# A change to a kernel

A Trainium2 kernel in Tile. Each change is traced through the code before it is run; then its result is given, and at the end why.

## The inputs

From the reference program:

~~~python
D_MODEL = 1024
BATCH = 1
SEQ = 256
DEPTH = 2
DEC_BATCH = 1
DEC_SEQ = 32
PAST_LEN = 256
CHUNK = 64
N_META = 16
WINDOW = 128
WINDOW_CHUNKS = WINDOW // CHUNK
SWA_CACHE = min(WINDOW, PAST_LEN)
ATTN_HEADS = 8
ATTN_KV_HEADS = 2
HEAD_DIM = 64
GROUP = ATTN_HEADS // ATTN_KV_HEADS
ATTN_SCALE = HEAD_DIM ** -0.5
RET_HEADS = 8
RET_DK = 64
RET_DV = 64
ATTN_WIDTH = ATTN_HEADS * HEAD_DIM
KV_WIDTH = ATTN_KV_HEADS * HEAD_DIM
RET_QK_WIDTH = RET_HEADS * RET_DK
RET_V_WIDTH = RET_HEADS * RET_DV
MIX_WIDTH = ATTN_WIDTH + RET_V_WIDTH
IN_WIDTH = ATTN_WIDTH + 2 * KV_WIDTH + 2 * RET_QK_WIDTH + 2 * RET_V_WIDTH
SPLIT_POINTS = (ATTN_WIDTH,
                ATTN_WIDTH + KV_WIDTH,
                ATTN_WIDTH + 2 * KV_WIDTH,
                ATTN_WIDTH + 2 * KV_WIDTH + RET_QK_WIDTH,
                ATTN_WIDTH + 2 * KV_WIDTH + 2 * RET_QK_WIDTH,
                ATTN_WIDTH + 2 * KV_WIDTH + 2 * RET_QK_WIDTH + RET_V_WIDTH)
D_FF = 2816
ROPE_BASE = 10000.0
def setup_inputs(seed: int = 0) -> dict:
    key = jax.random.key(seed)
    ks = jax.random.split(key, 20)
    def nrm(k, shape, scale):
        return scale * jax.random.normal(k, shape, jnp.float32)
    def gain(k, shape):
        return 1.0 + 0.1 * jax.random.normal(k, shape, jnp.float32)
    return {
        'x_prompt': nrm(ks[0], (BATCH, SEQ, D_MODEL), 1.0),
        'x_sample': nrm(ks[1], (DEC_BATCH, DEC_SEQ, D_MODEL), 1.0),
        'cache_swa_k': nrm(ks[2], (DEPTH, DEC_BATCH, SWA_CACHE, ATTN_KV_HEADS, HEAD_DIM), 1.0),
        'cache_swa_v': nrm(ks[3], (DEPTH, DEC_BATCH, SWA_CACHE, ATTN_KV_HEADS, HEAD_DIM), 1.0),
        'state_ret': nrm(ks[4], (DEPTH, DEC_BATCH, RET_HEADS, RET_DK, RET_DV), 1.0),
        'meta_tokens': nrm(ks[5], (N_META, D_MODEL), 1.0),
        'w_in': nrm(ks[6], (DEPTH, D_MODEL, IN_WIDTH), D_MODEL ** -0.5),
        'w_out': nrm(ks[7], (DEPTH, MIX_WIDTH, D_MODEL), MIX_WIDTH ** -0.5),
        'attn_sinks': nrm(ks[8], (DEPTH, ATTN_HEADS), 0.5),
        'ffn1_w_in': nrm(ks[9], (DEPTH, D_MODEL, 2 * D_FF), D_MODEL ** -0.5),
        'ffn1_w_out': nrm(ks[10], (DEPTH, D_FF, D_MODEL), D_FF ** -0.5),
        'ffn2_w_in': nrm(ks[11], (DEPTH, D_MODEL, 2 * D_FF), D_MODEL ** -0.5),
        'ffn2_w_out': nrm(ks[12], (DEPTH, D_FF, D_MODEL), D_FF ** -0.5),
        'norm_ffn1_pre': gain(ks[13], (DEPTH, D_MODEL)),
        'norm_ffn1_post': gain(ks[14], (DEPTH, D_MODEL)),
        'norm_mix_pre': gain(ks[15], (DEPTH, D_MODEL)),
        'norm_mix_post': gain(ks[16], (DEPTH, D_MODEL)),
        'norm_ffn2_pre': gain(ks[17], (DEPTH, D_MODEL)),
        'norm_ffn2_post': gain(ks[18], (DEPTH, D_MODEL)),
        'final_norm': gain(ks[19], (D_MODEL,)),
    }
def setup_inputs(seed=0):
    import zlib
    import numpy as np
    out = dict(_drawn_inputs(seed))
    spreads = {}
    factors = {'attn_sinks': 8.0}
    for name, (base, spread) in spreads.items():
        noise = np.random.default_rng([zlib.crc32(name.encode()), seed]).standard_normal(out[name].shape)
        drawn = base * np.exp(spread * noise) if base else spread * noise
        out[name] = __import__('jax').numpy.asarray(drawn.astype(out[name].dtype))
    for name, factor in factors.items():
        out[name] = (out[name] * factor).astype(out[name].dtype)
    return out
~~~

## The kernel

This version passes the check below. Parts that the changes do not touch are left out, as marked.

~~~python
from contextlib import ExitStack
import numpy as np
import concourse.bass as bass
import concourse.tile as tile
from concourse import mybir
from concourse._compat import with_exitstack
F32 = mybir.dt.float32
F32R = mybir.dt.float32r
ACTF = mybir.ActivationFunctionType
ALU = mybir.AluOpType
AXX = mybir.AxisListType.X
P = 128
DM = 1024
KD = DM // P
DEPTH = 2
NMETA = 16
# ... lines 17 to 19 left out
N = NMETA + SEQ + DEC
# ... lines 21 to 25 left out
HD = 64
# ... lines 27 to 33 left out
BUFS = 10
AHEAD = 8
# ... lines 36 to 48 left out
D_TRANS = 6500
D_PV = 9300
KT = 10500
VT = 8500
ROT = 1550
RVT = 4938
RSTART = (2612, 1550)
R_PAIR = 3100
R_OUT = 5040
# ... lines 58 to 64 stand in the diff
    f = 10000.0 ** (-np.arange(HD // 2, dtype=np.float64) / (HD // 2))
    fr = np.tile(f, 4)
    sgn = np.where(np.arange(P) % HD < HD // 2, 1.0, -1.0)
    ang = fr[:, None] * pos[None, :]
    rot = np.stack([np.cos(ang), sgn[:, None] * np.sin(ang)], 1)
    lg = np.log1p(-np.exp2(-5.0 - np.arange(H, dtype=np.float64)))
    j = np.arange(P)[:, None]
    dec = np.zeros((P, H, 320))
    i = np.arange(SA)[None, :]
    key = np.arange(N - P, N)[:, None]
    qi = np.arange(256, N)[None, :]
    same = ((key >= 256) & (key < SA) & (qi < SA)) | ((key >= SA) & (qi >= SA))
    for h in range(H):
        dec[:, h, 48:] = np.where(i >= j, np.exp(lg[h] * np.maximum(i - j, 0)), 0.0) / 8.0
        dec[:, h, :48] = np.where(same & (qi >= key), np.exp(lg[h] * np.maximum(qi - key, 0)), 0.0) / 8.0
# ... lines 80 to 83 left out
    kt = N - P + t
    kdec[:, 2] = np.where((kt >= 256) & (kt < SA), np.exp(lg[None, :] * np.maximum(SA - kt, 0)), 0.0)
    kdec[:, 3] = np.where(kt >= SA, np.exp(lg[None, :] * np.maximum(N - kt, 0)), 0.0)
    hp = np.repeat(np.arange(H).reshape(4, 2), HD, axis=1).reshape(4, P).T
    gq = np.exp(lg[hp][:, :, None] * np.arange(DEC)[None, None, :]) / 8.0
    fin = np.zeros((P, 8))
    fin[:, 0], fin[:, 1] = np.cos(fr * TEND), -sgn * np.sin(fr * TEND)
    fin[:, 2], fin[:, 3] = np.cos(fr * DEC), -sgn * np.sin(fr * DEC)
    fin[:, 4:8] = np.exp(lg[hp] * DEC)
    blk = np.kron(np.eye(2), np.ones((HD, HD)))
    c = {"ident": np.eye(P), "rot": rot, "dec": dec, "kdec": kdec, "gq": gq, "fin": fin, "blk": blk}
    return {k: np.ascontiguousarray(v.astype(np.float32)) for k, v in c.items()}
@with_exitstack
def tile_hybrid_step(ctx, tc, I, O):
    nc = tc.nc
    PE, ACT, DVE, POOL, SP = nc.tensor, nc.scalar, nc.vector, nc.gpsimd, nc.sync
    const = ctx.enter_context(tc.tile_pool(name="const", bufs=1))
    wp = ctx.enter_context(tc.tile_pool(name="wp", bufs=1))
    ap = ctx.enter_context(tc.tile_pool(name="ap", bufs=1))
    ps = ctx.enter_context(tc.tile_pool(name="ps", bufs=8, space=bass.MemoryType.PSUM))
    ctx.enter_context(tc.manual_schedule())
    def bank():
        return ps.tile([P, 512], F32, tag="bk", name="bk")
    chunks = []
    def ch_ffn_in(w):
        v = w.rearrange("(k p) (s c) -> p k s c", p=P, s=2)
        for g in range(KF // 2):
            for kk in range(KD // 2):
                chunks.append((v[:, 2 * kk:2 * kk + 2, :, g * 256:(g + 1) * 256], dict(k=2, s=2)))
    def ch_cols(w, c0, nk):
        v = w.rearrange("(k p) c -> p k c", p=P)
        for kk in range(nk // 2):
            chunks.append((v[:, 2 * kk:2 * kk + 2, c0:c0 + 512], dict(k=2)))
    def ch_pair(w, c0):
        v = w.rearrange("(k p) c -> p k c", p=P)
        for kk in range(KD // 4):
            chunks.append((v[:, 4 * kk:4 * kk + 4, c0:c0 + 256], dict(k=4)))
    def ch_qkv(w):
# ... lines 122 to 141 stand in the diff
            r = wp.tile([P, 1024], F32, tag="raw", bufs=RAWS, name="raw")
            if "s" in dims:
                v = r.rearrange("p (k s c) -> p k s c", **dims)
                for k in range(2):
                    SP.dma_start(out=v[:, k], in_=src[:, k])
                    if st["dma"] == 0 and k == 0:
                        between()
            else:
                SP.dma_start(out=r.rearrange("p (k c) -> p k c", **dims), in_=src)
            raws[st["dma"]] = r
            st["dma"] += 1
    def split_one():
        i = st["split"]
# ... lines 155 to 162 stand in the diff
            eng.tensor_copy(hi, r)
        DVE.tensor_tensor(out=lo, in0=r, in1=hi.bitcast(F32), op=ALU.subtract)
        split[i] = (hi, lo)
        if i % 2:
            raws.pop(i // 2)
# ... lines 168 to 174 stand in the diff
        i = st["use"]
        st["use"] += 1
        while st["split"] <= i:
            split_one()
        return split.pop(i)
    threads = {"a": [], "r": []}
    clock = [0.0]
    later = []
    A, R = threads["a"], threads["r"]
    def tick(ns):
        clock[0] += ns
        advance()
        while later and later[0][0] <= clock[0]:
            later.pop(0)[1]()
        for nm, q in threads.items():
            while q and clock[0] >= q[0][1]:
                f, _, free = q.pop(0)
                f()
                if not free:
                    break
    def flush():
        while later:
            later.pop(0)[1]()
        while threads["a"] or threads["r"]:
            for q in threads.values():
                if q:
                    q.pop(0)[0]()
    def mm3(out, w, c, xh, xl, first, last, part=(0, 1)):
        hi, lo = w
        a, b = hi[:, c * P:(c + 1) * P], lo[:, c * P:(c + 1) * P]
        if 0 in part:
            PE.matmul(out=out, lhsT=a, rhs=xh, start=first, stop=False)
            PE.matmul(out=out, lhsT=b, rhs=xh, start=False, stop=False)
        if 1 in part:
            PE.matmul(out=out, lhsT=a, rhs=xl, start=False, stop=last)
    def group4(nk, xh, xl, n, order, done, tail=2, lead=1):
        bk = [bank() for _ in range(4)]
        ws = [piece() for _ in range(lead)]
        for part in range(2):
            for k in range(lead):
                for m in range(4):
                    mm3(bk[m][:, :n], ws[k], m, xh(k), xl(k), k == 0, False, (part,))
                st["free"] += part
                if lead > 1 or part:
                    tick(1550 if lead == 1 else 1033 - 516 * part)
        for k in range(lead, nk - tail):
# ... lines 221 to 223 left out
            st["free"] += 1
            tick(1550)
        ws = [piece() for _ in range(tail)]
        st["last"] = ws[-1][0], xh(nk - 1), n
        for i, m in enumerate(order):
# ... lines 229 to 232 left out
            if i == 3:
                st["free"] += tail
# ... lines 235 to 240 left out
    def group2(xh, xl, n, done):
        bk = [bank() for _ in range(2)]
        for k in range(6):
# ... lines 244 to 247 left out
            st["free"] += k % 2
            tick(775)
        w = piece()
        for m in range(2):
# ... lines 252 to 254 left out
            st["free"] += m
            tick(775)
    def cload(name, shape, eng=ACT):
        t = const.tile(shape, F32, name="c_" + name)
# ... lines 259 to 267 left out
    start = ExitStack()
    xin = start.enter_context(tc.tile_pool(name="xin", bufs=1, side="right", reuse_waits="tile"))
# ... lines 270 to 275 left out
    POOL.dma_start(out=xtok[0][0:NMETA], in_=I["meta_tokens"])
    POOL.dma_start(out=xtok[2][NMETA:TT[2][1]], in_=I["x_sample"][0])
# ... lines 278 to 285 left out
    def x_in(hf, w=(0, 0, 0)):
        for t, (t0, tn) in enumerate(TT):
# ... lines 288 to 295 left out
            dst = x[:, 4 * hf:4 * hf + 4, t0:t0 + tn]
# ... lines 297 to 333 left out
    def late_loads():
        for i, nm in enumerate(["norm_ffn1_post", "norm_mix_pre", "norm_mix_post", "norm_ffn2_pre", "norm_ffn2_post"]):
            POOL.dma_start(out=gr5[16 * i:16 * i + 16], in_=I[nm].rearrange("l (k p) -> (l k) p", p=P))
        for t, nm in ((rot, "rot"), (kdec, "kdec"), (gqt, "gq"), (fint, "fin"), (blk, "blk")):
            POOL.dma_start(out=t, in_=I[nm])
        for j in range(2):
            POOL.dma_start(out=sinkp[64 * j:64 * j + 64], in_=sink_ap(2 * j, [[0, 64], [8, DEPTH], [4, 2], [1, 2]]))
        for b, h0 in enumerate((0, 2, 1, 3)):
            POOL.dma_start(out=sinks[32 * b:32 * b + 32], in_=sink_ap(h0, [[0, 32], [8, DEPTH], [4, 2]]))
            POOL.dma_start(out=sinkm[16 * b:16 * b + 16], in_=sink_ap(h0, [[0, 16], [4, 2]]))
        for l in range(DEPTH):
            for nm in "kv":
                POOL.dma_start(out=O["sample_swa_" + nm][l, 0, 0:P - DEC], in_=I["cache_swa_" + nm][l, 0, DEC:P])
        for a, b in ((nsinkp, sinkp), (nsinks, sinks), (nsinkm[0:64], sinkm[0:64])):
            POOL.tensor_scalar(out=a, in0=b, scalar1=-1.0, scalar2=None, op0=ALU.mult)
    def acts(n, dt=F32R):
        return [ap.tile([P, N], dt, tag="act", bufs=2 * KD, name="act") for _ in range(n)]
# ... lines 351 to 355 left out
    def stat_sq(k, acc, first, eng=POOL):
        sq = acc if k == first else ap.tile([P, N], F32, tag="sq", bufs=2, name="sq")
# ... lines 358 to 360 left out
    def small(name, tag=None, bufs=1):
        return ap.tile([P, N], F32, tag=tag or name, bufs=bufs, name=name)
    def pre_norm(pre, prev):
# ... lines 364 to 366 left out
        if prev:
            lo0 = prev.first(ua)
            for k in range(1, KD + 1):
                if k < KD:
                    prev.step(k)
# ... lines 372 to 378 left out
                if k > 1:
                    stat_sq(k - 1, acc, 1, DVE if k > KA else POOL)
                if k == R0:
                    prev.residual0()
            stat_sq(0, acc, 1, DVE)
        else:
# ... lines 385 to 388 left out
            def rest():
                x_in(1)
                start.close()
# ... lines 392 to 394 left out
            later.append((X2, rest))
            for k in range(4, KD):
                later.append((X2 + PREP * (k - 3), lambda k=k: prep(k)))
            for k in range(KD):
                later.append((X2 + SQ0 + SQD * k, lambda k=k: stat_sq(k, acc, 0)))
            later.sort(key=lambda e: e[0])
        st["cap"] = st["use"] + (11 if prev else CAP0)
        def stats():
            b = bank()
            PE.matmul(out=b[:, T0:N], lhsT=ones, rhs=acc[:, T0:], start=True, stop=True)
            sd = small("sd")
            if prev is None:
                ACT.activation(out=sd[:, T0:], in_=b[:, T0:N], func=ACTF.Sqrt, scale=1.0 / DM, bias=epst)
            else:
                DVE.scalar_tensor_tensor(out=sd[:, T0:], in0=b[:, T0:N], scalar=1.0 / DM, in1=prev.se[:, T0:], op0=ALU.mult,
                                         op1=ALU.add)
                ACT.activation(out=sd[:, T0:], in_=sd[:, T0:], func=ACTF.Sqrt)
            DVE.reciprocal(out=rb[:, T0:], in_=sd[:, T0:])
            st["cap"] = 1 << 30
        return (lambda k: ua[k][:, T0:]), (lambda k: ua[KD + k][:, T0:]), rb, stats
    T0 = 0
    class Post:
        def __init__(self, post, nxt):
# ... lines 418 to 421 left out
            self.last = None
        def done0(self, m, bk):
            y = bk[m][:, :N - T0]
            sq = ap.tile([P, N], F32, tag="sq", bufs=2, name="sq") if m else self.acc
            ACT.activation(out=sq[:, T0:], in_=y, func=ACTF.Square)
            DVE.tensor_scalar(out=self.yg[m][:, T0:], in0=y, scalar1=gain(*self.post, 4 + m), scalar2=None, op0=ALU.mult)
            if m:
                POOL.tensor_tensor(out=self.acc[:, T0:], in0=self.acc[:, T0:], in1=sq[:, T0:], op=ALU.add)
        def done1(self, m, bk):
            self.bk = bk
            if m == 0 and self.nxt:
                self.xg = small("xg", tag="sd")
                POOL.tensor_scalar(out=self.xg[:, T0:], in0=x[:, 0, T0:], scalar1=gain(*self.nxt, 0), scalar2=None,
                                   op0=ALU.mult)
            y = bk[m][:, :N - T0]
            sq = ap.tile([P, N], F32, tag="sq", bufs=2, name="sq")
# ... lines 438 to 440 left out
            else:
                self.last = sq
        def finish(self):
            b = bank()
            PE.matmul(out=b[:, T0:N], lhsT=ones, rhs=self.acc[:, T0:], start=True, stop=False)
            PE.matmul(out=b[:, T0:N], lhsT=ones, rhs=self.last[:, T0:], start=False, stop=True)
# ... lines 447 to 451 left out
        def first(self, ua):
# ... lines 453 to 456 left out
            for j in range(1, KD):
                POOL.tensor_tensor(out=x[:, j, T0:], in0=x[:, j, T0:], in1=self.s[:, T0:], op=ALU.mult)
            DVE.scalar_tensor_tensor(out=ua[0][:, T0:], in0=y, scalar=gg, in1=t, op0=ALU.mult, op1=ALU.add)
            def lo():
                DVE.scalar_tensor_tensor(out=t, in0=y, scalar=gg, in1=t, op0=ALU.mult, op1=ALU.add)
                DVE.tensor_tensor(out=ua[KD][:, T0:], in0=t, in1=ua[0][:, T0:].bitcast(F32), op=ALU.subtract)
            return lo
# ... lines 464 to 467 left out
        def step(self, k):
            if k < 4:
                DVE.scalar_tensor_tensor(out=x[:, k, T0:], in0=self.bk[k][:, :N - T0], scalar=gain(*self.post, k),
                                         in1=x[:, k, T0:], op0=ALU.mult, op1=ALU.add)
            else:
                DVE.tensor_tensor(out=x[:, k, T0:], in0=x[:, k, T0:], in1=self.yg[k - 4][:, T0:], op=ALU.add)
            if k == KD - 1:
                ACT.activation(out=self.se[:, T0:], in_=self.s[:, T0:], func=ACTF.Square, scale=EPS ** 0.5)
# ... lines 476 to 483 stand in the diff
        if after:
            after()
        n = N - T0
        with tc.tile_pool(name="ffn", bufs=1, reuse_waits="tile") as fp:
# ... lines 488 to 496 stand in the diff
                DVE.tensor_tensor(out=tg[:, T0:], in0=bk[j][:, :n], in1=rb[:, T0:], op=ALU.mult)
                ACT.activation(out=sg[:, T0:], in_=tg[:, T0:], func=ACTF.Silu)
                DVE.tensor_tensor(out=tu[:, T0:], in0=bk[2 + j][:, :n], in1=rb[:, T0:], op=ALU.mult)
                DVE.tensor_tensor(out=tu[:, T0:], in0=tu[:, T0:], in1=sg[:, T0:], op=ALU.mult)
                ACT.activation(out=hh[a][:, T0:], in_=tu[:, T0:], func=ACTF.Copy)
                DVE.tensor_tensor(out=hl[a][:, T0:], in0=tu[:, T0:], in1=hh[a][:, T0:].bitcast(F32), op=ALU.subtract)
            def done(g):
                def f(m, bk):
                    if g and m >= 2:
                        pair(g, m - 2, bk)
                    if g == 0 and m == 1 and prev:
                        stats()
# ... lines 509 to 514 stand in the diff
                        pair(0, j, bk)
                if g == 2 and prev and last:
                    prev.unscale()
                if g == 2 and not prev:
                    late_loads()
                if g == 4 and not prev:
                    late_gains()
                if last and 4 <= g < 10:
                    fin.x_in(*divmod(g - 4, 2))
# ... lines 524 to 529 stand in the diff
            ACT.preload_act_table(ACTF.Sqrt)
            if not last:
                group4(KF, hx, lx, n, range(4), p.done1)
                p.finish()
                hold(*st["last"])
            else:
                fin.p = p
                later.append((clock[0] + 3000, fin.y_in))
                group4(KF, hx, lx, n, range(4), fin.done1, TAILF)
                fin.finish()
        return p
    class Final:
        TN = 96
        def start(self, fp):
            self.fp = fp
            self.gf = fp.tile([P, DM], F32, name="gf")
            SP.dma_start(out=self.gf, in_=bass.AP(tensor=I["final_norm"].tensor, offset=0, ap=[[0, P], [1, DM]]))
            self.xt = fp.tile([P, 3, DM], F32, name="xtm")
            self.xg = fp.tile([P, 3, DM], F32, name="xgm")
            self.sq = fp.tile([P, DM], F32, name="sqm")
            self.yt = fp.tile([P, 3, 512], F32, name="ytm")
            self.sm = fp.tile([P, 5, 4], F32, name="smm")
            self.tb = {}
# ... lines 553 to 578 left out
        def finish(self):
            n, sm, p = self.TN, self.sm, self.p
            self.tr(2)
            sb = bank()
            for i, a in enumerate((p.acc, p.last)):
                for t in range(3):
                    PE.matmul(out=sb[0:n, 4 * i + t:4 * i + t + 1], lhsT=a[:, self.tok(t)], rhs=ones[:, 0:1], start=True,
                              stop=True)
            self.tr(3)
            v, s, q, w, r2 = (sm[0:n, i, 0:3] for i in range(5))
            DVE.tensor_copy(s, sb[0:n, 0:3])
            DVE.tensor_tensor(out=v, in0=sb[0:n, 4:7], in1=s, op=ALU.add)
            ACT.activation(out=v, in_=v, func=ACTF.Sqrt, scale=1.0 / DM, bias=epst[0:n])
            DVE.reciprocal(out=v, in_=v)
            for t in range(3):
# ... lines 594 to 600 left out
                if t == 1:
                    POOL.tensor_tensor(out=self.xg[0:n, t], in0=xt, in1=self.gf[0:n], op=ALU.mult)
# ... lines 603 to 612 left out
                    SP.dma_start(out=O["y_prompt"][0, a:a + n], in_=xg)
                else:
                    SP.dma_start(out=O["y_prompt"][0, a:SEQ], in_=xg[0:SEQ - a])
                    ACT.dma_start(out=O["y_sample"][0], in_=xg[SEQ - a:n])
    fin = Final()
    def mixer(l, prev):
        nonlocal T0
        lastl = l == DEPTH - 1
        t0 = NMETA if lastl else 0
# ... lines 622 to 629 stand in the diff
        for d in range(2):
            SP.dma_start(out=ck[:, :, d], in_=I["cache_swa_k"][l, 0])
        cv = tl("cv", [P, 2, HD])
        SP.dma_start(out=cv, in_=I["cache_swa_v"][l, 0])
        s0 = tl("s0", [P, 4, HD])
        SP.dma_start(out=s0, in_=I["state_ret"][l, 0].rearrange("(q two) d e -> (two d) q e", two=2))
        qr = tl("qr", [P, 4, N])
        qa = tl("qa", [P, 2, 4, 2, CH])
        qs = tl("qs", [P, 2, 2, DEC])
        qm = None if lastl else tl("qm", [P, 2, 2, NMETA])
        at = [tl(f"at{i}", [P, 464]) for i in range(4)]
        kr = tl("kr", [P, 4, N])
        vt = tl("vt", [P, 3, 4 * P])
        qg = tl("qg", [P, 4, 2, DEC])
        POOL.memset(qg, 0.0)
        cr = tl("cr", [P, 2, N])
        kd = tl("kd", [P, 2, N])
        kc = tl("kc", [P, 2, P])
        vpc = {nm: tl("vp" + nm, [P, P]) for nm in VP}
        ah, al = tl("ah", [P, 4, N], F32R), tl("al", [P, 4, N], F32R)
        mh, ml = [ah[:, k] for k in range(4)], [al[:, k] for k in range(4)]
        def rot_tables():
# ... lines 652 to 660 stand in the diff
                y = bk[m][:, :N - c]
                DVE.tensor_tensor(out=t2[:, m], in0=y, in1=cr[:, 1, c:], op=ALU.mult)
                DVE.tensor_tensor(out=t1[:, m], in0=y, in1=cr[:, 0, c:], op=ALU.mult)
            for q in range(4):
                o = q ^ 1
                SP.dma_start(out=t3[32 * q:32 * q + 32], in_=t2[32 * o:32 * o + 32])
            def add():
                POOL.tensor_tensor(out=dst[:, 2 * i:2 * i + 2, c:], in0=t1, in1=t3, op=ALU.add)
            return add
        held = {}
        def done_rot(i, dst):
            def f(m, bk):
                if m == 1:
                    later.append((clock[0] + ROT, rotate(bk, i, dst)))
            return f
        k2 = tl("k2", [P, 4, 4, 2, HD])
        def k_trans(p):
            b = bank()
            for t, o in enumerate((0, P, N - P)):
                PE.transpose(out=b[:, t * P:(t + 1) * P], in_=kr[:, p, o:o + P], identity=ident)
            src = b[:, 0:3 * P].rearrange("p (t h d) -> p t h d", t=3, h=2)
            for i, n, dst in ((0, 3, 0), (2, 1, 3)):
                kx = kdec[:, dst:dst + n, 2 * p:2 * p + 2].rearrange("p t (h o) -> p t h o", o=1).to_broadcast([P, n, 2, HD])
                DVE.tensor_tensor(out=k2[:, p, dst:dst + n], in0=src[:, i:i + n], in1=kx, op=ALU.mult)
        def states(b, heads):
            for h in range(H)[heads]:
                p, par = divmod(h, 2)
                s = slice(64 * par, 64 * par + 64)
                for t in range(4):
                    c = (p + 4 * (t == 3)) * HD
# ... lines 691 to 700 stand in the diff
            POOL.tensor_tensor(out=stt[:, 1], in0=s0, in1=stt[:, 1], op=ALU.add)
            for w in range(2):
                POOL.tensor_scalar(out=sb[:, w], in0=stt[:, w], scalar1=fint[:, 2 * w + 1:2 * w + 2], scalar2=None, op0=ALU.mult)
                POOL.tensor_scalar(out=sa[:, w], in0=stt[:, w], scalar1=fint[:, 2 * w:2 * w + 1], scalar2=None, op0=ALU.mult)
            for q in range(4):
                o = q ^ 1
                SP.dma_start(out=sc[32 * q:32 * q + 32], in_=sb[32 * o:32 * o + 32])
            POOL.tensor_tensor(out=sa, in0=sa, in1=sc, op=ALU.add)
            for w, o in enumerate(("prompt_ret", "sample_ret")):
# ... lines 710 to 716 stand in the diff
                    b = bank()
                    for t, o in enumerate((0, P, N - P)):
                        PE.transpose(out=b[:, t * P:(t + 1) * P], in_=zr[:, o:o + P], identity=ident)
                    ACT.activation(out=vt[:, :, p * P:(p + 1) * P],
                                   in_=b[:, 0:3 * P].rearrange("p (t c) -> p t c", t=3), func=ACTF.Copy)
                R.append((tr, clock[0] + RVT, False))
                if m == 1:
                    queue_ret(i)
            return f
        def ret_scores(p):
            bs = [bank() for _ in range(2)]
            for o, k0, q0, q1 in ((t0, 0, t0, SA), (SA, P, P, SA), (416, N - P, 256, N)):
                for par in range(2):
                    s = slice(64 * par, 64 * par + 64)
                    PE.matmul(out=bs[par][:, o:o + q1 - q0], lhsT=kr[s, p, k0:k0 + P], rhs=qr[s, p, q0:q1], start=True, stop=True)
            for par in range(2):
                a, b, h = at[2 * (p % 2) + par], bs[par], 2 * p + par
                for o, d0, d1 in ((t0, 48 + t0, 320), (SA, 48, 192), (416, 0, 48)):
                    e = o + d1 - d0
                    DVE.tensor_tensor(out=a[:, o:e], in0=b[:, o:e], in1=dec[:, h, d0:d1], op=ALU.mult)
        osb = tl("osb", [P, 4, N])
        def ret_out(p):
# ... lines 739 to 741 left out
            c = [slice((2 * p + par) * HD, (2 * p + par + 1) * HD) for par in range(2)]
            for par in range(2):
                PE.matmul(out=o[par][:, t0:SA], lhsT=vt[:, 0, c[par]], rhs=a[par][:, t0:SA], start=True, stop=False)
# ... lines 745 to 750 left out
            ACT.activation(out=osb[:, p, t0:], in_=b[:, t0:N], func=ACTF.Copy)
        def queue_ret(i):
            def g():
                pr = slice(2 * i, 2 * i + 2)
                for par in range(2):
                    s = slice(64 * par, 64 * par + 64)
                    DVE.tensor_tensor(out=qg[s, pr, par], in0=qr[s, pr, SA:N], in1=gqt[s, pr], op=ALU.mult)
                ret_scores(2 * i)
            t = clock[0] + RSTART[i]
            R.append((g, t, False))
            for j in range(2):
                p, u = 2 * i + j, t + j * R_PAIR
                if j:
                    R.append((lambda p=p: ret_scores(p), u, False))
                R.append((lambda p=p: ret_out(p), u + R_OUT, False))
                R.append((lambda p=p: norm_sq(p), u + R_OUT + R_SQ, True))
                R.append((lambda p=p: norm(p), u + R_OUT + R_NORM, False))
                R.append((lambda p=p: k_trans(p), u + R_OUT + R_KT, False))
            R.sort(key=lambda e: e[1])
        nsq = {}
        def norm_sq(p):
            nsq[p] = ap.tile([P, N], F32, tag="sq", bufs=2, name="sq")
            ACT.activation(out=nsq[p][:, t0:], in_=osb[:, p, t0:], func=ACTF.Square)
        def norm(p):
# ... lines 775 to 788 stand in the diff
                    DVE.tensor_tensor(out=kd[s, g], in0=y[s, :N], in1=rb[s], op=ALU.mult)
                    o = slice(64 - 64 * g, 128 - 64 * g)
                    SP.dma_start(out=kd[o, g], in_=kd[s, g])
                def tr():
                    b = bank()
                    PE.transpose(out=b[:, 0:P], in_=zk[:, 144:272], identity=ident)
                    PE.transpose(out=b[0:DEC, P:2 * P], in_=zk[:, SA:N], identity=ident)
# ... lines 796 to 802 stand in the diff
                    POOL.dma_start(out=O["prompt_swa_k"][l, 0].rearrange("t g d -> t (g d)"), in_=kt[:, 0])
# ... lines 804 to 810 stand in the diff
                    b2 = bank()
                    dsts = [(b if i < 4 else b2)[0:e - a, (i % 4) * P:(i % 4 + 1) * P]
                            for i, (a, e) in enumerate(VP.values())]
                    for (a, e), dst in zip(VP.values(), dsts):
                        PE.transpose(out=dst, in_=zv[:, a:e], identity=ident)
                    for i, (nm, dst) in enumerate(zip(VP, dsts)):
                        a, e = VP[nm]
                        ACT.activation(out=vpc[nm][0:e - a], in_=dst, func=ACTF.Copy)
                    POOL.dma_start(out=O["prompt_swa_v"][l, 0].rearrange("t g d -> t (g d)"), in_=vpc["I"])
                    POOL.dma_start(out=O["sample_swa_v"][l, 0, P - DEC:P].rearrange("t g d -> t (g d)"), in_=vpc["S"][0:DEC])
                A.append((tr, clock[0] + VT, False))
        def done_q(g):
            def f(m, bk):
                y = bk[m]
                o = t0 if g else 0
# ... lines 826 to 828 left out
                DVE.scalar_tensor_tensor(out=qa[:, g, :, m], in0=y[:, NMETA - o:SA - o].rearrange("p (c t) -> p c t", c=4),
                                         scalar=-0.125, in1=rb[:, NMETA:SA].rearrange("p (c t) -> p c t", c=4),
                                         op0=ALU.mult, op1=ALU.mult)
                scaled(qs[:, g, m], SA, N)
                if qm is not None:
                    scaled(qm[:, g, m], 0, NMETA)
                if m == 1:
                    queue_attn(g)
# ... lines 837 to 844 stand in the diff
                for b in ([slice(0, 2)] if nk[0] == nk[1] else [slice(0, 1), slice(1, 2)]):
                    DVE.tensor_reduce(out=sm[r, 0, a, b], in_=S[:, b, K0 - 1:K0 + nk[b.start]], axis=AXX, op=ALU.min)
                for b in range(2):
                    e = slice(K0 - 1, K0 + nk[b])
                    ACT.activation(out=pt[r, a, b, e], in_=S[:, b, e], func=ACTF.Exp, scale=-1.0, bias=sm[r, 0, a, b:b + 1],
                                   accum_out=sm[r, 1, a, b:b + 1])
            def norm():
                DVE.reciprocal(out=sm[r, 2, 0:np_], in_=sm[r, 1, 0:np_])
                for a in range(np_):
                    for b in range(2):
                        w = pt[r, a, b, K0:K0 + parts[a][1][b]]
                        rd = sm[r, 2, a, b:b + 1]
# ... lines 857 to 860 left out
            return pt, norm
        def attn_pair(g, c0):
# ... lines 863 to 865 left out
            def scores():
                bs = [bank() for _ in range(2)]
                for u, c in enumerate(cs):
                    for par in range(2):
                        s = slice(64 * par, 64 * par + 64)
                        PE.matmul(out=bs[par][:, 256 * u + K0:256 * u + K0 + nk[u]],
                                  lhsT=qa[s, g, c - 1].rearrange("p j t -> p (j t)"), rhs=kd[s, g, WIN[c][0]:WIN[c][1]],
                                  start=True, stop=True)
                parts = [(bs[par].rearrange("p (u n) -> p u n", u=2), nk,
# ... lines 875 to 881 stand in the diff
                    for i, (nm, n) in enumerate(PIECES[c]):
                        for par in range(2):
                            PE.transpose(out=bs[u][0:n, (2 * i + par) * P:(2 * i + par + 1) * P],
                                         in_=e["pt"][:, par, u, o:o + n], identity=ident)
                        o += n
                for u, c in enumerate(cs):
                    for i, (nm, n) in enumerate(PIECES[c]):
                        src = bs[u][0:n, 2 * i * P:(2 * i + 2) * P].rearrange("p (a t) -> p a t", a=2)
                        if i:
                            DVE.tensor_copy(pT[0:n, u, i], src)
                        else:
                            ACT.activation(out=pT[0:n, u, i], in_=src, func=ACTF.Copy)
                e["pT"] = pT
            def pv():
                ob = bank()[:, 0:4 * CH].rearrange("p (j c t) -> p j c t", j=2, c=2)
                todo = [(u, i, nm, n) for u, c in enumerate(cs) for i, (nm, n) in enumerate(PIECES[c])]
                todo.sort(key=lambda x_: x_[3] <= 64)
                for w, (u, i, nm, n) in enumerate(todo):
                    for par in range(2):
                        PE.matmul(out=ob[64 * par:64 * par + 64, :, u], lhsT=vpc[nm][0:n, g * HD:g * HD + HD],
                                  rhs=e["pT"][0:n, u, i, par].rearrange("p (j t) -> p j t", j=2), start=w == 0,
# ... lines 903 to 908 left out
        def side_unit(q, n, t0, sink, meta):
# ... lines 910 to 912 left out
            def scores():
                b = bank()
                v = b.rearrange("p (g n) -> p g n", g=2)
                for g in range(2):
                    for o, k in ((0, kd[:, :, 0:NMETA]),) if meta else ((0, kc), (P, kd[:, :, SA:N])):
                        for par in range(2):
                            s = slice(64 * par, 64 * par + 64)
                            k_ = k[s, g]
                            PE.matmul(out=v[2 * n * par:2 * n * par + 2 * n, g, K0 + o:K0 + o + k_.shape[1]],
                                      lhsT=q[s, g].rearrange("p j t -> p (j t)"), rhs=k_, start=True, stop=True)
# ... lines 923 to 929 stand in the diff
                        PE.transpose(out=b[0:m, (2 * i + g) * P:(2 * i + g) * P + rows],
                                     in_=e["pt"][0:rows, 0, g, K0 + o:K0 + o + m], identity=ident[0:rows, 0:rows])
                for i, (o, m) in enumerate(pcs):
                    DVE.tensor_copy(pT[0:m, i, :, 0:rows],
                                    b[0:m, 2 * i * P:(2 * i + 2) * P].rearrange("p (g t) -> p g t", g=2)[:, :, 0:rows])
                e["pT"], e["pcs"] = pT, pcs
            def pv():
                ob = bank()[:, 0:4 * n].rearrange("p (j t) -> p j t", j=4)
                pcs = e["pcs"]
                for i, (o, m) in enumerate(pcs):
                    src = vpc["E"] if meta else (cv.rearrange("p g d -> p (g d)") if i == 0 else vpc["S"])
                    for g in range(2):
                        for par in range(2):
                            PE.matmul(out=ob[64 * par:64 * par + 64, 2 * g:2 * g + 2],
                                      lhsT=src[0:m, g * HD:g * HD + HD],
                                      rhs=e["pT"][0:m, i, g, 2 * n * par:2 * n * par + 2 * n], start=i == 0 and g == 0,
                                      stop=i == len(pcs) - 1 and g == 1)
                dh, dl = ah[:, :, t0:t0 + n], al[:, :, t0:t0 + n]
# ... lines 948 to 950 left out
        def queue_attn(g):
            us = [attn_pair(g, c) for c in (1, 3)]
            if g == 1:
                us.append(side_unit(qs, DEC, SA, nsinks[:, l], False))
                if qm is not None:
                    us.append(side_unit(qm, NMETA, 0, nsinkm[0:64], True))
            t = clock[0] + START[g]
            todo = []
            for i, u in enumerate(us):
                for f, d in zip((u[0], u[3], u[1], u[2]), (0, D_NORM, D_TRANS, D_PV)):
                    todo.append((f, t + i * D_UNIT + d, d == D_NORM))
            A.extend(todo)
            A.sort(key=lambda e: e[1])
        zgs = []
# ... lines 965 to 971 stand in the diff
            mh.extend(acts(4))
            ml.extend(acts(4))
            for p in range(4):
                zg, o = zgs[p // 2][:, p % 2, T0:], osb[:, p, T0:]
                ACT.activation(out=zg, in_=zg, func=ACTF.Silu)
                DVE.tensor_tensor(out=o, in0=o, in1=zg, op=ALU.mult)
# ... lines 978 to 983 stand in the diff
        advance(2)
        for m in range(2):
            done_q(0)(m, first)
        rot_tables()
        xq = [lambda k, f=f: f(k)[:, t0:] for f in (xh, xl)]
        group2(*xq, N - t0, done_q(1))
        for i in range(2):
            group2(xh, xl, N, done_rot(i, kr))
            group2(*xq, N - t0, done_rot(i, qr))
            group2(xh, xl, N, done_rv(i))
        if lastl:
            T0 = NMETA
        n = N - T0
        group2(xh, xl, n, done_g(0))
# ... lines 998 to 1004 stand in the diff
        ACT.preload_act_table(ACTF.Sqrt)
        group4(KD, ox, lx, n, range(4), p.done1)
        sbank = bank()
        states(sbank, slice(0, 1))
        p.finish()
        states(sbank, slice(1, 8))
        def after():
            state_out(sbank)
            mix.close()
        return p, after
    prev = None
    for l in range(DEPTH):
        prev = ffn((0, l), (1, l), (2, l), prev)
        prev, after = mixer(l, prev)
        prev = ffn((4, l), (5, l), (0, l + 1) if l < DEPTH - 1 else None, prev, after)
# ... lines 1020 to 1025 left out
def kernel(**inputs):
# ... lines 1027 to 1030 left out
    arrays, I, O = {}, {}, {}
    given = {name: np.ascontiguousarray(inputs[name]) for name in _INS}
    given.update(shape_tables())
    for name, a in given.items():
        arrays[f"in_{name}_dram"] = a
        I[name] = nc.dram_tensor(f"in_{name}_dram", a.shape, mybir.dt.from_np(a.dtype), kind="ExternalInput").ap()
    for i, (name, shape) in enumerate(_OUTS):
        O[name] = nc.dram_tensor(f"out_{i}_dram", shape, F32, kind="ExternalOutput").ap()
# ... lines 1039 to 1042 left out
~~~

## The check

Each version is built for the chip and then run in the instruction-level simulator with its race detector on. The run must end, and the outputs must be finite and agree with the reference within bounds. A version can fail by a data race, a semaphore race, a deadlock, NaN or inf, wrong values, a read of memory that it has not written, or a refusal by the build. The simulator fills memory that was never written with NaN and refuses most reads of bytes that still belong to an earlier tile. Tile gives a tile its slot at its first write; tiles of one tag take their slots in the order in which the code first writes them, while other ready work may be reordered; a deadlock over slots is found when the kernel is built. The race detector takes semaphore waits and drains, with what follows from them, as order. Queue order serves between TensorE's matmuls and transposes, except in the row-tile case below; on another engine it does not order a compute instruction's write after an earlier compute instruction's read, whatever the distance. It also counts as data races, when nothing orders them, two engines on one PSUM bank and 32-partition quadrant, reads included; two matmuls from different row tiles of one tiling mode into one bank and quadrant; and two Pool instructions in which different Q7 cores both read or both write the same 16 partitions, the cores being counted from each operand's start partition. A wait on an engine's compute instruction covers its earlier compute instructions. Most reads of SBUF or PSUM bytes last written under another tensor's name are refused, padding included.

## Change 1, to the kernel above

~~~diff
--- before.py
+++ after.py
@@ -58,7 +58,8 @@
 R_SQ = 1475
 R_NORM = 2663
 R_KT = 7100
-UNSCALE = 3000
+UNSCALE = 1500
+EXTRA = 8
 RAWS = 4
 def shape_tables():
     pos = np.concatenate([np.arange(CH - NMETA, TEND), np.arange(DEC)]).astype(np.float64)
@@ -122,20 +123,36 @@
         v = w[:, 0:1024].rearrange("(k p) (s c) -> p k s c", p=P, s=2)
         for kk in range(KD // 2):
             chunks.append((v[:, 2 * kk:2 * kk + 2, :, 0:256], dict(k=2, s=2)))
+    edges = []
     for l in range(DEPTH):
+        if l:
+            edges.append(2 * len(chunks))
         ch_ffn_in(I["ffn1_w_in"][l])
         ch_cols(I["ffn1_w_out"][l], 512, KF)
         ch_cols(I["ffn1_w_out"][l], 0, KF)
+        edges.append(2 * len(chunks))
         ch_qkv(I["w_in"][l])
         for c0 in (C_Q + 256, C_RK, C_RQ, C_RV, C_RK + 256, C_RQ + 256, C_RV + 256, C_G, C_G + 256):
             ch_pair(I["w_in"][l], c0)
         ch_cols(I["w_out"][l], 512, KD)
         ch_cols(I["w_out"][l], 0, KD)
+        edges.append(2 * len(chunks))
         ch_ffn_in(I["ffn2_w_in"][l])
         ch_cols(I["ffn2_w_out"][l], 512, KF)
         ch_cols(I["ffn2_w_out"][l], 0, KF)
+    extra = {b + j for b in edges for j in range(EXTRA)}
+    ring = [0]
+    for i in range(2 * len(chunks)):
+        ring.append(ring[-1] + (i not in extra))
+    xw = []
+    def open_extra():
+        xw.append(ExitStack())
+        st["xw"] = xw[-1].enter_context(tc.tile_pool(name="xw", bufs=1, side="right", reuse_waits="tile"))
+    def close_extra():
+        st["xw"] = None
+        xw.pop().close()
     raws, split = {}, {}
-    st = {"dma": 0, "split": 0, "use": 0, "free": 0, "cap": 1 << 30, "ramp": 0}
+    st = {"dma": 0, "split": 0, "use": 0, "free": 0, "xw": None, "cap": 1 << 30, "ramp": 0}
     def load_to(c, between=lambda: None):
         while st["dma"] < min(c, len(chunks)):
             src, dims = chunks[st["dma"]]
@@ -155,8 +172,10 @@
         eng = ACT if i else DVE
         load_to(i // 2 + 1)
         r = raws[i // 2][:, (i % 2) * 512:(i % 2) * 512 + 512]
-        hi = wp.tile([P, 512], F32R, tag="hi", bufs=BUFS, name="hi")
-        lo = wp.tile([P, 512], F32R, tag="lo", bufs=BUFS, name="lo")
+        if i in extra:
+            hi, lo = (st["xw"].tile([P, 512], F32R, name=nm) for nm in ("xhi", "xlo"))
+        else:
+            hi, lo = (wp.tile([P, 512], F32R, tag=nm, bufs=BUFS, name=nm) for nm in ("hi", "lo"))
         if eng is ACT:
             ACT.activation(out=hi, in_=r, func=ACTF.Copy)
         else:
@@ -168,7 +187,8 @@
         st["split"] += 1
         load_to((i + 1) // 2 + RAWS)
     def advance(most=2):
-        while most and st["split"] < min(st["free"] + AHEAD, 2 * len(chunks)) and st["split"] < st["cap"]:
+        while most and st["split"] < min(st["cap"], 2 * len(chunks)) and ring[st["split"] + 1] - ring[st["free"]] <= AHEAD and (
+                st["split"] not in extra or st["xw"]):
             split_one()
             most -= 1
     def piece():
@@ -476,8 +496,11 @@
         def unscale(self):
             rs = small("rs")
             DVE.reciprocal(out=rs[:, T0:], in_=self.s[:, T0:])
+            def part(k):
+                POOL.tensor_tensor(out=x[:, k, T0:], in0=x[:, k, T0:], in1=rs[:, T0:], op=ALU.mult)
             for k in range(KD):
-                POOL.tensor_tensor(out=x[:, k, T0:], in0=x[:, k, T0:], in1=rs[:, T0:], op=ALU.mult)
+                later.append((clock[0] + UNSCALE * k, lambda k=k: part(k)))
+            later.sort(key=lambda e: e[0])
     def ffn(pre, post, nxt, prev, after=None):
         last = nxt is None
         xh, xl, rb, stats = pre_norm(pre, prev)
@@ -488,9 +511,6 @@
             tmp = {nm: [fp.tile([P, N], F32, name=f"{nm}{i}") for i in range(2)] for nm in ("tg", "sg", "tu")}
             hh = [fp.tile([P, N], F32R, name=f"hh{j}") for j in range(KF)]
             hl = [fp.tile([P, N], F32R, name=f"hl{j}") for j in range(KF)]
-            if last:
-                fin.start(fp)
-            state = {}
             def pair(g, j, bk):
                 a = 2 * g + j
                 tg, sg, tu = (tmp[nm][j] for nm in ("tg", "sg", "tu"))
@@ -509,6 +529,10 @@
                 return f
             for g in range(KF // 2):
                 if g == 1:
+                    if prev:
+                        close_extra()
+                    if last:
+                        fin.start(fp)
                     if not prev:
                         stats()
                     for j in range(2):
@@ -524,6 +548,8 @@
                 bk = group4(KD, xh, xl, n, (0, 2, 1, 3), done(g), lead=2 if prev and g == 0 else 1)
             if prev and not last:
                 later.append((clock[0] + UNSCALE, prev.unscale))
+            if not last:
+                open_extra()
             p = Post(post, nxt)
             hx, lx = (lambda k: hh[k][:, T0:]), (lambda k: hl[k][:, T0:])
             group4(KF, hx, lx, n, range(4), p.done0)
@@ -622,8 +648,14 @@
         xh, xl, rb, stats = pre_norm((2, l), prev)
         mix = ExitStack()
         mp = mix.enter_context(tc.tile_pool(name="mix", bufs=1, reuse_waits="tile"))
+        mtmp = ExitStack()
+        short = []
         def tl(name, shape, dt=F32, tag=None, bufs=1):
             return mp.tile(shape, dt, tag=tag or name, bufs=bufs, name=name)
+        def tt(name, shape, dt=F32, tag=None, bufs=1):
+            if not short:
+                short.append(mtmp.enter_context(tc.tile_pool(name="mtmp", bufs=1, reuse_waits="tile")))
+            return short[0].tile(shape, dt, tag=tag or name, bufs=bufs, name=name)
         dec = tl("dec", [P, H, 320])
         SP.dma_start(out=dec, in_=I["dec"])
         ck = tl("ck", [P, 2, 2, HD])
@@ -652,9 +684,9 @@
             POOL.tensor_tensor(out=cr, in0=rot, in1=rb.rearrange("p (o t) -> p o t", o=1).to_broadcast([P, 2, N]),
                               op=ALU.mult)
         def rotate(bk, i, dst):
-            t1 = tl("t1", [P, 2, N], bufs=2)
-            t2 = tl("t2", [P, 2, N], bufs=1)
-            t3 = tl("t3", [P, 2, N], bufs=1)
+            t1 = tt("t1", [P, 2, N], bufs=2)
+            t2 = tt("t2", [P, 2, N], bufs=1)
+            t3 = tt("t3", [P, 2, N], bufs=1)
             c = 0 if dst is kr else t0
             t1, t2, t3 = t1[:, :, c:], t2[:, :, c:], t3[:, :, c:]
             for m in range(2):
@@ -691,10 +723,9 @@
                     PE.matmul(out=b[s, c:c + HD], lhsT=k2[:, p, t, par], rhs=vt[:, min(t, 2), h * HD:h * HD + HD],
                               start=t in (0, 3), stop=t in (2, 3))
         def state_out(b):
-            sa, sb = tl("t1", [P, 2, N], bufs=2), tl("t1", [P, 2, N], bufs=2)
-            sc, stt = tl("t2", [P, 2, N]), tl("t3", [P, 2, N])
-            sa, sb, sc, stt = (t.rearrange("p a n -> p (a n)")[:, 0:8 * HD].rearrange("p (w q d) -> p w q d", w=2, q=4)
-                               for t in (sa, sb, sc, stt))
+            two = [tl(nm, [P, 4, N]).rearrange("p a n -> p (a n)")[:, 0:16 * HD].rearrange(
+                "p (i w q d) -> p i w q d", i=2, w=2, q=4) for nm in ("qr", "kr")]
+            sa, sb, sc, stt = (t[:, i] for t in two for i in range(2))
             ACT.activation(out=stt, in_=b.rearrange("p (w q d) -> p w q d", w=2, q=4), func=ACTF.Copy)
             POOL.tensor_tensor(out=s0, in0=s0, in1=fint[:, 4:8].rearrange("p (q o) -> p q o", o=1).to_broadcast([P, 4, HD]),
                                op=ALU.mult)
@@ -710,7 +741,7 @@
                 POOL.dma_start(out=O[o][l, 0].rearrange("(q two) d e -> (two d) q e", two=2), in_=sa[:, w])
         def done_rv(i):
             def f(m, bk):
-                zr = tl("zr", [P, N], bufs=2)
+                zr = tt("zr", [P, N], bufs=2)
                 p = 2 * i + m
                 DVE.tensor_tensor(out=zr, in0=bk[m][:, :N], in1=rb, op=ALU.mult)
                 def tr():
@@ -775,14 +806,14 @@
             o, sq = osb[:, p, t0:], nsq.pop(p)[:, t0:]
             b = bank()
             PE.matmul(out=b[:, t0:N], lhsT=blk, rhs=sq, start=True, stop=True)
-            sd = tl("gsd", [P, N], bufs=2)[:, t0:]
+            sd = tt("gsd", [P, N], bufs=2)[:, t0:]
             ACT.activation(out=sd, in_=b[:, t0:N], func=ACTF.Sqrt, scale=1.0 / HD, bias=epst)
             DVE.reciprocal(out=sd, in_=sd)
             POOL.tensor_tensor(out=o, in0=o, in1=sd, op=ALU.mult)
         def done_kv(m, bk):
             if m == 0:
                 y = bk[0]
-                zk = tl("zk", [P, N])
+                zk = tt("zk", [P, N])
                 DVE.tensor_tensor(out=zk, in0=y[:, :N], in1=rb, op=ALU.mult)
                 for g in range(2):
                     s = slice(64 * g, 64 * g + 64)
@@ -796,7 +827,7 @@
                     for g in range(2):
                         PE.transpose(out=b[:, (2 + g) * P:(3 + g) * P], in_=ck[:, g].rearrange("p a d -> p (a d)"),
                                      identity=ident)
-                    kt = tl("kt", [P, 2, P])
+                    kt = tt("kt", [P, 2, P])
                     ACT.activation(out=kt[:, 0], in_=b[:, 0:P], func=ACTF.Copy)
                     ACT.activation(out=kt[0:DEC, 1], in_=b[0:DEC, P:2 * P], func=ACTF.Copy)
                     ACT.activation(out=kc, in_=b[:, 2 * P:4 * P].rearrange("p (g c) -> p g c", g=2), func=ACTF.Copy)
@@ -804,7 +835,7 @@
                     POOL.dma_start(out=O["sample_swa_k"][l, 0, P - DEC:P].rearrange("t g d -> t (g d)"), in_=kt[0:DEC, 1])
                 A.append((tr, clock[0] + KT, False))
             else:
-                zv = tl("zv", [P, N])
+                zv = tt("zv", [P, N])
                 DVE.tensor_tensor(out=zv, in0=bk[1][:, :N], in1=rb, op=ALU.mult)
                 def tr():
                     b = bank()
@@ -837,8 +868,8 @@
             return f
         K0 = 16
         def softmax(parts, rows):
-            pt = tl("pt", [P, 2, 2, 208], bufs=2)
-            sm = tl("sm", [P, 3, 2, 2], bufs=2)
+            pt = tt("pt", [P, 2, 2, 208], bufs=2)
+            sm = tt("sm", [P, 3, 2, 2], bufs=2)
             r, np_ = slice(0, rows), len(parts)
             for a, (S, nk, sink) in enumerate(parts):
                 DVE.tensor_copy(S[:, :, K0 - 1:K0], sink.rearrange("p (b o) -> p b o", o=1))
@@ -875,7 +906,7 @@
                           nsinkp[:, l, g, par:par + 1].to_broadcast([P, 2])) for par in range(2)]
                 e["pt"], e["norm"] = softmax(parts, P)
             def trans():
-                pT = tl("pT", [P, 2, 2, 2, P], bufs=2)
+                pT = tt("pT", [P, 2, 2, 2, P], bufs=2)
                 bs = [bank() for _ in range(2)]
                 for u, c in enumerate(cs):
                     o = K0
@@ -923,7 +954,7 @@
                 e["pt"], e["norm"] = softmax([(v[0:rows], (nk, nk), sink)], rows)
             def trans():
                 b = bank()
-                pT = tl("pT", [P, 2, 2, 2, P], bufs=2)[:, 0]
+                pT = tt("pT", [P, 2, 2, 2, P], bufs=2)[:, 0]
                 pcs = ((0, NMETA),) if meta else ((0, P), (P, DEC))
                 for i, (o, m) in enumerate(pcs):
                     for g in range(2):
@@ -965,7 +996,7 @@
         def done_g(i):
             def f(m, bk):
                 if m == 0:
-                    zgs.append(tl("zg", [P, 2, N], tag="t1", bufs=2))
+                    zgs.append(tt("zg", [P, 2, N], tag="t1", bufs=2))
                 DVE.tensor_tensor(out=zgs[i][:, m, T0:], in0=bk[m][:, :N - T0], in1=rb[:, T0:], op=ALU.mult)
             return f
         def gate_out():
@@ -978,6 +1009,7 @@
                 ACT.activation(out=mh[4 + p][:, T0:], in_=o, func=ACTF.Copy)
                 DVE.tensor_tensor(out=ml[4 + p][:, T0:], in0=o, in1=mh[4 + p][:, T0:].bitcast(F32), op=ALU.subtract)
         first = group4(KD, xh, xl, N, (2, 3, 0, 1), lambda m, bk: stats() if m == 0 else None, lead=2)
+        close_extra()
         done_kv(0, first[2:])
         done_kv(1, first[2:])
         ACT.preload_act_table(ACTF.Exp)
@@ -998,7 +1030,9 @@
         group2(xh, xl, n, done_g(1))
         flush()
         gate_out()
-        later.append((clock[0] + UNSCALE, prev.unscale))
+        mtmp.close()
+        open_extra()
+        prev.unscale()
         p = Post((3, l), (4, l))
         ox, lx = (lambda k: mh[k][:, T0:]), (lambda k: ml[k][:, T0:])
         group4(KD, ox, lx, n, range(4), p.done0)
~~~

### Trace

1. The hunks, in order.
- Constants: `UNSCALE` 3000 to 1500, new `EXTRA = 8`.
- Chunk list: `edges`, `extra`, `ring`, and a right-side pool `xw` with `open_extra`/`close_extra`.
- `split_one`: pieces in `extra` take tiles `xhi`/`xlo` from `xw` (bufs=1); others keep the `hi`/`lo` tags.
- `advance`: lookahead counted by `ring`; extra pieces need an open `xw`.
- `unscale`: the eight Pool multiplies on `x[:, k]` become `later` entries.
- `ffn`: `fin.start(fp)` moves to `g == 1`, `state` removed, `close_extra` at `g == 1`, `open_extra` before `Post`.
- `mixer`: new pool `mtmp` through `tt` for t1, t2, t3, zr, gsd, zk, kt, zv, pt, sm, pT, zg.
- `state_out`: scratch now two new tiles on tags `qr` and `kr`.
- `close_extra` after the first mixer `group4`; at the end `mtmp.close()`, `open_extra()`, direct `prev.unscale()`.

2. Piece numbers. KF = 2816/128 = 22. `ch_ffn_in` gives 11×4 = 44 chunks, each `ch_cols(..., KF)` gives 11, so one ffn is 66 chunks, 132 pieces. The mixer has 4 + 9×2 + 4 + 4 = 30 chunks, 60 pieces. Edges: 132, 192, 324 (start of layer 1), 456, 516. `extra` holds 132..139, 192..199, and so on. Each run is exactly the KD = 8 pieces of the first `group4` of the next stage.

3. Do opens and closes pair? ffn1 of layer 0 opens before `Post`; the mixer closes after `first`; the mixer opens after `gate_out`; ffn2 closes at `g == 1` (`prev` set) and opens again since `nxt` is (0, 1); layer 1 repeats, and the last ffn closes and does not reopen. Five opens, five closes, five edges. `piece()` forces a split of an extra index only inside those first groups, where `xw` is open. `xw` sits on the right side, so it does not nest with `fp` or `mix`; `xin` was closed by `start.close()` in the first ffn. Pairing is sound.

4. How many slots do the extra tiles get? The line is `hi, lo = (st["xw"].tile([P, 512], F32R, name=nm) for nm in ("xhi", "xlo"))`. No `tag` and no `bufs` is given, and the pool has `bufs=1`. The default tag is the name, so all eight `xhi` tiles share one 2 KiB slot and all eight `xlo` tiles share another. The kernel's own convention agrees: tiles that need separate slots get distinct names, `name=f"hh{j}"`, `name=f"{nm}{i}"`, while the ring tiles state `bufs=BUFS`. Piece 133's `xhi` therefore cannot be written until every reader of piece 132's `xhi` is done.

5. Run the first use: the mixer's `group4(KD, ..., lead=2)`. `ws = [piece() for _ in range(lead)]` takes pieces 132 and 133 together. Then:
- part 0, k=0: `mm3` reads hi(132), lo(132) for m = 0..3;
- part 0, k=1: reads hi(133), lo(133);
- part 1, k=0: `PE.matmul(out=out, lhsT=a, rhs=xl, ...)` reads hi(132) again;
- part 1, k=1: reads hi(133).
The last read of hi(132) follows the first read of hi(133). All four go into the same `bk[m]`, so the accumulation onto one tile chains them, and the Trainium skill, "TensorE: Matmul & The Clock Gate", states that matmuls start and end in program order. So: part 1 on 132 waits for part 0 on 133, which waits for the ACT copy into hi(133), which waits for the slot, which is released only after part 1 on 132. The cycle is closed whatever the schedule.

6. A second cycle comes even earlier in program order. During the two ffn1 output groups `xw` is open. With `ring[133] - ring[free]`: ring[132] = 132 and ring stays 132 through index 140. The test `<= AHEAD` (8) holds once `free` reaches 124. From then `advance(2)` on each `tick` emits splits 132, 133, and onward, while pieces 124..131 are still being consumed. The ACT copy into `xhi` for 133 is traced before `p.done1` and `p.finish()` work on ACT, and before the mixer's `pre_norm` that produces `ua`. The readers of piece 132 need `ua`. Under `tc.manual_schedule()`, if ACT keeps trace order, that copy blocks the ACT work that `ua` depends on. The exact ordering rule of that mode is not printed; step 5 does not need it. The `tail=2` section also takes two pieces at once (138, 139) and loops `m` over both, the same shape of cycle.

7. Is there a way out through `reuse_waits="tile"`? The option is used in the passing code on `xin`, `ffn` and `mix`, where `mix` still gives `bufs=2` to t1, pt and zg when two must be live. Slots there are counted per tag, so the option does not add slots. If each tile had its own slot the pool would take 16 × 2 KiB = 32 KiB per partition, which matches the effort to free `mtmp` first, but the printed line does not ask for that.

8. `state` removed. Lines 509 to 514 are printed in the diff and `done(g)` is printed whole; neither uses `state`. `pair(0, j, bk)` uses `bk`. No name error in the printed lines.

9. `fin.start(fp)` at `g == 1`: its first user is `fin.x_in` at `g >= 4`, later in the same loop. `gf` is loaded before `finish`. Closed.

10. `mtmp`. It opens at the first `tt` call, in `done_kv(0, ...)`, after `close_extra()`, nested inside `mix`. All `A`, `R` and `later` closures have run by the end of `flush()`, and `gate_out()` reads `zgs` before `mtmp.close()`. After the close only `states` and `state_out` run; they use `k2`, `vt`, `s0`, all in `mp`. Slot counts per tag are unchanged.

11. `state_out`. N = 16 + 256 + 32 = 304; 4×304 = 1216 ≥ 16×64 = 1024. `sa`, `sb` are halves of the new `qr` tile; `sc`, `stt` halves of the new `kr` tile. `stt` is written by the ACT copy of the whole bank, `sb` and `sa` for w = 0, 1 by Pool, `sc` by four DMAs over 128 partitions, each before its read. The old `qr` and `kr` have their last readers in `ret_scores`, `g` and `k_trans`, all flushed. One slot per tag suffices here.

12. `unscale`. In the mixer the entries fall at clock + 0..10500; the first output group ticks about 8×1550 = 12400, then a second group follows, so all eight `part(k)` are traced before `done1` reads `x[:, 0]`. For the last ffn, `prev.unscale()` at `g == 2` ends 10500 later, within group 2's 12400, before `fin.x_in` at `g == 4`. In other ffns the entries run inside the 22-piece groups. Order on `x` is kept.

13. Weighing. Steps 8 to 12 close. The one certain fault is the single slot for `xhi`/`xlo`: `lead=2` needs pieces 132 and 133 live together, giving a wait cycle between the slot release, the ACT split and the TensorE chain. A slot deadlock is found when the kernel is built, before any data could race or go wrong. A space refusal is unlikely, since the pool takes only 4 KiB. The forecast is a deadlock.

Verdict before the run: it deadlocks (chance of passing: 7 in 100).

### Result

The version deadlocked.

~~~text
DeadlockException: Deadlock detected!
Tile xhi_2737 (needed by I-2739, InstActivation from kernel.py::180) is waiting for a slot of tag 'xhi' (without tag= or offset=, a tile's tag is its name) of pool 'xw' (bufs=1); all of that tag's slots are held by xhi_2721.
Tile raw_2741 (needed by I-2742, InstDMACopy from kernel.py::167) is waiting for a slot of tag 'raw' (without tag= or offset=, a tile's tag is its name) of pool 'wp' (bufs=4); all of that tag's slots are held by raw_2613, raw_2648, raw_2683, raw_2718.
If the tiles on a line above must be live at the same time, raise bufs= for their tag or give some of them another tag.
  line 1073, in kernel: with _tile.TileContext(nc) as tc:
~~~

## Trying a fix

Steps 4 and 5 found this fault: `xhi_2737`, wanted by an activation copy, waits on `xhi_2721`, the only slot of tag 'xhi' in 'xw' (bufs=1). The stalled `raw_2741` likely follows from it. The repair must supply `EXTRA` slots for both `xhi` and `xlo`.

~~~diff
--- before.py
+++ after.py
@@ -174,5 +174,5 @@
         r = raws[i // 2][:, (i % 2) * 512:(i % 2) * 512 + 512]
         if i in extra:
-            hi, lo = (st["xw"].tile([P, 512], F32R, name=nm) for nm in ("xhi", "xlo"))
+            hi, lo = (st["xw"].tile([P, 512], F32R, tag=nm, bufs=EXTRA, name=nm) for nm in ("xhi", "xlo"))
         else:
             hi, lo = (wp.tile([P, 512], F32R, tag=nm, bufs=BUFS, name=nm) for nm in ("hi", "lo"))
~~~

Each opening of `xw` serves at most eight pieces, so every `xhi` and `xlo` gets a slot at once and no copy waits for a reader of an earlier extra piece; raw tiles then drain. The new risk is space: 32 KiB per partition instead of 4. The `mtmp` tiles come to 32992 bytes and are closed while `xw` is open, so it should fit. A hidden race in the moved scratch is the lesser risk. Chance of passing: 80 in 100.

The patched version was refused by the build.

~~~text
ValueError: Not enough space for pool "ffn" with 97.46875 kb per partition, max_allocated=0 in MemoryType.SB. There was 76.1875 kb per partition left
  Pool allocated at kernel.py:510
  line 1074, in kernel: tile_hybrid_step(tc, I, O)
~~~

### A second try, on top of the first

The slot deadlock is gone; a space fault that the 4 KiB `xw` hid now shows. The 97.46875 KiB of "ffn" is the 44 `hh`/`hl` tiles (52.25), the six `tmp` tiles (7.125) and the tiles of `Final.start` (4 + 12 + 12 + 4 + 6, plus 80 bytes padded to 96). A pool is sized whole, so calling `fin.start(fp)` only at `g == 1` still reserves that space while `xw` holds 32 KiB; 76.1875 KiB is left. The change's move of `fin.start` needs what `mtmp` has: a pool of its own, opened after `close_extra()` and closed before `fp`. Fewer extra slots would bring the deadlock back.

~~~diff
--- before.py
+++ after.py
@@ -533,5 +533,6 @@
                         close_extra()
                     if last:
-                        fin.start(fp)
+                        fs = ExitStack()
+                        fin.start(fs.enter_context(tc.tile_pool(name="fin", bufs=1, reuse_waits="tile")))
                     if not prev:
                         stats()
@@ -564,4 +565,5 @@
                 group4(KF, hx, lx, n, range(4), fin.done1, TAILF)
                 fin.finish()
+                fs.close()
         return p
     class Final:
~~~

At its opening "ffn" now needs 59.375 of 76.1875 KiB. After `close_extra()` about 108.19 KiB is free, against 97.47 for "ffn" and "fin" together. The new pool nests in `fp` as `mtmp` nests in `mix`, and tile-wise waits guard bytes that `xw` held. The risks are a left-out use of the final tiles after `fin.finish()`, which the end of `fp` bounded already, and a race or second deadlock that no run has yet reached. Chance of passing: 80 in 100.

The patched version passed the check.

The passing run confirms both repairs together; it proves no hunk alone, and the patched version was not run on a chip. The patch cures both faults and gives up nothing of the change. The first try's "it should fit" was false: it left out the final tiles. "The repair must supply `EXTRA` slots" and "Fewer extra slots would bring the deadlock back" do not follow from step 5, whose cycle needs two; they rest on step 6, where the copies of all the extra pieces are traced before the ACT work that `ua` depends on.

## Why change 1 failed

The deciding rule comes from the message: a tile without `tag=` or `offset=` takes its name as its tag, so the pool's `bufs=1` gives all extra pieces one slot per name. Before the change `tag="hi", bufs=BUFS`, ten slots, protected the same `lead=2` loop.

The second rule, of space, decided the first try and not change 1: a pool reserves the slots of all its tags when it opens, however late one is first used.

On a chip. The build stops while the instructions are being ordered, so no program exists and nothing reaches a chip.

The trace in hindsight. Steps 4 and 5 decided it; the message confirms that the tag is the name and that `reuse_waits="tile"` added no slot (step 7).

Step 9's "Closed" held for the order of uses but missed the space. Moving the call to `g == 1` did not move the reservation, and the 32 KiB that step 7 worked out then left too little for "ffn".

Step 10 is false in "After the close only `states` and `state_out` run": `prev.unscale()`, two `group4` calls and `p.finish()` also run, none on an `mtmp` tile.

Step 12's "8×1550 = 12400" rested on left-out lines: the printed ticks give 6×1550 = 9300 per group. The conclusion survives, since two groups give 18600, above 10500.

Step 6's two further cycles rested on the unprinted order of `manual_schedule` and on the left-out tail loop. Both need the shared slot, which the patched version lacks; the message does not say which cycle was met.

To carry over. When a change moves tiles to another pool or tag, count for each tag (the name, where no `tag=` or `offset=` is given) its slots against the tiles that must be live at once. Look for a consumer loop that returns to an earlier tile after reading a later one. Then total the space with every slot counted, each open pool at its whole size.
